# A change to a kernel

A Trainium2 kernel in Tile. Each change is traced through the code before it is run; then its result is given, and at the end why.

## The inputs

From the reference program:

~~~python
D_MODEL = 1024
BATCH = 1
SEQ = 1024
DEPTH = 1
N_MEM = 256
Q_BLOCK = 128
RMS_EPS = 1e-6
NEG_INF = -1e30
ROPE_THETA = 10000.0
POS_OFFSET_MAX = 1024
DIFF_HEADS = 8
DIFF_HALF_DIM = 32
DIFF_V_DIM = 2 * DIFF_HALF_DIM
DIFF_QK_WIDTH = DIFF_HEADS * 2 * DIFF_HALF_DIM
DIFF_WIDTH = DIFF_HEADS * DIFF_V_DIM
MLA_HEADS = 8
MLA_Q_RANK = 256
MLA_KV_RANK = 128
MLA_NOPE_DIM = 64
MLA_ROPE_DIM = 32
MLA_QK_DIM = MLA_NOPE_DIM + MLA_ROPE_DIM
MLA_V_DIM = 64
MLA_WIDTH = MLA_HEADS * MLA_V_DIM
MIX_WIDTH = DIFF_WIDTH + MLA_WIDTH
IN_SPLITS = (DIFF_QK_WIDTH,
             2 * DIFF_QK_WIDTH,
             2 * DIFF_QK_WIDTH + DIFF_WIDTH,
             2 * DIFF_QK_WIDTH + DIFF_WIDTH + MLA_Q_RANK,
             2 * DIFF_QK_WIDTH + DIFF_WIDTH + MLA_Q_RANK + MLA_KV_RANK)
IN_PROJ_WIDTH = IN_SPLITS[-1] + MLA_ROPE_DIM
MEM_HEADS = 4
MEM_HEAD_DIM = 128
MEM_WIDTH = MEM_HEADS * MEM_HEAD_DIM
N_GROUPS = 4
EXPERTS_PER_GROUP = 8
N_EXPERTS = N_GROUPS * EXPERTS_PER_GROUP
def setup_inputs(seed=0):
    out = dict(first_inputs(seed))
    for name, value in second_inputs(seed + 1).items():
        if name != "x":
            out[name + "_2"] = value
    return out
def setup_inputs(seed=0):
    import zlib
    import numpy as np
    out = dict(_drawn_inputs(seed))
    spreads = {}
    factors = {'diff_lambda_k2': 7.369,
     'norm_cross_g': 5.804,
     'norm_mem_g': 4.333,
     'b_group_router': 11.488,
     'b_expert_router': 3.342,
     'fox_q_gain_2': 7.179,
     'fox_k_gain_2': 8.0,
     'mlstm_i_bias_2': 200.0,
     'mlstm_h_gain_2': 4.057,
     'swa_q_gain_2': 8.0,
     'swa_k_gain_2': 8.0,
     'swa_sinks_2': 200.0,
     'rel_bias_2': 3.206}
    for name, (base, spread) in spreads.items():
        noise = np.random.default_rng([zlib.crc32(name.encode()), seed]).standard_normal(out[name].shape)
        drawn = base * np.exp(spread * noise) if base else spread * noise
        out[name] = jnp.asarray(drawn.astype(out[name].dtype))
    for name, factor in factors.items():
        out[name] = (out[name] * factor).astype(out[name].dtype)
    return out
~~~

## The kernel

This version passes the check below. Parts that the changes do not touch are left out, as marked.

~~~python
import math
from fractions import Fraction
from contextlib import ExitStack
import numpy as np
import concourse.bass as bass
import concourse.tile as tile
from concourse import mybir
from concourse._compat import with_exitstack
F32 = mybir.dt.float32
F32R = mybir.dt.float32r
I32 = mybir.dt.int32
U32 = mybir.dt.uint32
AF = mybir.ActivationFunctionType
OP = mybir.AluOpType
AX = mybir.AxisListType
PSUM = bass.MemoryType.PSUM
DRAM = bass.MemoryType.DRAM
P = 128
S = 1024
D = 1024
# ... lines 21 to 26 stand in the diff
PI_IN = 3.1415925
INV_FREQ = [float.fromhex(_x) for _x in (
    "0x1.0p+0", "0x1.1feb34p-1", "0x1.43d136p-2", "0x1.6c310ep-3", "0x1.99999ap-4", "0x1.ccab86p-5",
    "0x1.030dc4p-5", "0x1.235a72p-6", "0x1.47ae14p-7", "0x1.708938p-8", "0x1.9e7c6ep-9", "0x1.d22a5p-10",
    "0x1.0624dep-10", "0x1.26d42cp-11", "0x1.4b96bep-12", "0x1.74eea6p-13")]
GAINS = {}
def _gain_cols():
    col = 0
    for name, width in (
        ("norm_mix_g", 8), ("norm_cross_g", 8), ("norm_mem_g", 8), ("norm_ffn_g", 8),
        ("norm_final_g", 8), ("attn_norm_2", 8), ("ffn_norm_2", 8), ("mla_out_g", 4),
# ... lines 38 to 40 left out
    ):
        GAINS[name] = (col, width)
        col += width
    return col
NGAIN = _gain_cols()
class K:
    def __init__(self, ctx, tc, a, out):
# ... lines 48 to 50 left out
        ep = ctx.enter_context
        self.cp = ep(tc.tile_pool(name="cp", bufs=1))
        self.wp = ep(tc.tile_pool(name="wp", bufs=2))
        self.dp = ep(tc.tile_pool(name="dram", bufs=1, space=DRAM))
        self.pp = ep(tc.tile_pool(name="pp", bufs=2, space=PSUM))
    mark = staticmethod(lambda s: None)
# ... lines 57 to 59 left out
    def t(self, pool, shape, dt=F32, tag=None, bufs=None):
        return pool.tile(shape, dt, name=self.nm(tag), tag=tag, bufs=bufs)
    def ps(self, tag="mm", shape=(P, 512), bufs=None):
        return self.pp.tile(list(shape), F32, name=self.nm(tag), tag=tag, bufs=2)
    def hi(self, out, x):
        self.nc.scalar.copy(out, x)
    def lo(self, out, x, h, eng=None):
        (eng or self.nc.vector).tensor_tensor(out, x, h.bitcast(F32), op=OP.subtract)
    def load_w(self, src, kc, f):
        nc = self.nc
        out = []
        for c0 in range(0, kc, 4):
# ... lines 72 to 75 left out
            self.hi(h, raw)
            l = self.t(self.wp, [P, 4, P], F32R, tag="wlo", bufs=4)[:, :n, :f]
            self.lo(l, raw, h, nc.gpsimd)
            out += [(h[:, i], l[:, i]) for i in range(n)]
        return out
    def mm3(self, out, pairs):
        n = len(pairs)
        for i, ((lh, ll), (rh, rl)) in enumerate(pairs):
            self.nc.tensor.matmul(out, lh, rh, start=(i == 0), stop=False)
            self.nc.tensor.matmul(out, lh, rl, start=False, stop=False)
            self.nc.tensor.matmul(out, ll, rh, start=False, stop=(i == n - 1))
    def consts(self):
        nc, a, cp = self.nc, self.a, self.cp
        c = self.c = {}
        for name, shape in (("ident", [P, P]), ("ones", [P, P]), ("halves", [P, 2]), ("tri", [P, P]),
                            ("cmask", [P, P]), ("nmask", [P, P]), ("part", [P, 2]), ("stri", [P, P]), ("iota", [P, P]), ("desc", [P, 8]),
                            ("m128", [P, 7]), ("tok", [P, NB]), ("gains", [P, NGAIN])):
            c[name] = self.t(cp, shape, tag=name)
            nc.sync.dma_start(c[name], a[name])
        for name, src, m in (("identr", "ident", 1.0), ("nmaskr", "cmask", -1.0), ("nonesr", "ones", -1.0)):
            c[name] = self.t(cp, [P, P], F32R, tag=name)
            nc.vector.tensor_scalar(c[name], c[src], m, None, op0=OP.mult)
    def g(self, name, i=0):
        col, _ = GAINS[name]
        return self.c["gains"][:, col + i:col + i + 1]
    def rstd(self, pool, ss, scale, extra=1.0):
        V = self.nc.vector
        n = ss.shape[1]
        v, r, t = (self.t(pool, [P, n], tag=f"rs{x}{n}", bufs=2) for x in "vrt")
        V.tensor_scalar(v, ss, scale, EPS, op0=OP.mult, op1=OP.add)
        V.tensor_scalar(r.bitcast(I32), v.bitcast(I32), -0.5, float(0x5f3759df), op0=OP.mult, op1=OP.add)
        for e in (1.0, 1.0, extra):
            V.tensor_tensor(t, r, r, op=OP.mult)
            V.scalar_tensor_tensor(t, t, -0.5 * e, v, op0=OP.mult, op1=OP.mult)
            V.scalar_tensor_tensor(r, t, 1.5 * e, r, op0=OP.add, op1=OP.mult)
        return r
    def sums(self, sq, cols, tag):
        k = cols.shape[1]
        nb = sq.shape[1] // P
        ps = self.ps(tag)[:, :nb * k]
        for b in range(nb):
            self.nc.tensor.matmul(ps[:, b * k:(b + 1) * k], sq[:, b * P:(b + 1) * P], cols, start=(b == 0), stop=(b == nb - 1))
        return ps
    def rows(self, r, tag):
        n = r.shape[1]
        ps = self.ps(tag)[:, :n * P]
        for b in range(n):
            self.nc.tensor.transpose(ps[:, b * P:(b + 1) * P], r[:, b:b + 1].to_broadcast([P, P]), self.c["ident"])
        return ps
    def norm_part(self, pool, xs, gain, t0, w, hh, hl, half=512, sqb=3, tag="T"):
        nc = self.nc
        nch = len(xs)
        sl = slice(t0, t0 + w)
        acc = None
        for c in range(nch):
            sq = self.t(pool, [P, half], tag="sq", bufs=sqb)[:, :w]
            nc.scalar.activation(sq, xs[c][:, sl], AF.Square)
            if acc is not None:
                nc.vector.tensor_tensor(sq, sq, acc, op=OP.add)
            acc = sq
        r = self.rows(self.rstd(pool, self.sums(acc, self.c["ones"][:, 0:1], tag), 1.0 / (nch * P)), tag)
        for c in range(nch):
            if hl is None:
                nc.vector.scalar_tensor_tensor(hh[c][:, sl], xs[c][:, sl], self.g(gain, c), r, op0=OP.mult, op1=OP.mult)
                continue
            y = self.t(pool, [P, half], tag="ny", bufs=2)[:, :w]
            nc.vector.scalar_tensor_tensor(y, xs[c][:, sl], self.g(gain, c), r, op0=OP.mult, op1=OP.mult)
            self.hi(hh[c][:, sl], y)
            self.lo(hl[c][:, sl], y, hh[c][:, sl], nc.gpsimd if c % 2 else nc.vector)
    def proj_t(self, w, hh, hl, m, ntok, sink):
        kc = len(hh)
        for t0 in range(0, ntok, 512):
            n = min(512, ntok - t0)
            ps = self.ps()[:m, :n]
            self.mm3(ps, [(w[c], (hh[c][:, t0:t0 + n], hl[c][:, t0:t0 + n])) for c in range(kc)])
            sink(ps, t0, n)
# ... lines 152 to 160 left out
    def first(self):
# ... lines 162 to 168 left out
        with ExitStack() as aes:
            des = ExitStack()
            hp = des.enter_context(tc.tile_pool(name="hp", bufs=1, side="right"))
            hh, hl = ([self.t(hp, [P, S], F32R, tag=f"{n}{c}") for c in range(8)] for n in ("hh", "hl"))
            with tc.tile_pool(name="xp1", bufs=2) as xp:
                for t0 in range(0, S, 512):
                    xs = []
# ... lines 176 to 198 left out
            with tc.tile_pool(name="mlad", bufs=1, side="right") as mp:
# ... lines 200 to 220 left out
        with tc.tile_pool(name="outn", bufs=1) as np_:
# ... lines 222 to 237 left out
    def mla_norm(self, tp, mo, t0, pool=None):
# ... lines 239 to 241 left out
    def out_first(self):
        nc, tc, a = self.nc, self.tc, self.a
        with tc.tile_pool(name="mxp", bufs=1, side="right") as mp:
# ... lines 245 to 250 left out
            for c in range(8):
                nc.sync.dma_start(self.xs[c], a["xT"][c * P:(c + 1) * P, :])
                w = self.load_w(a["w_out"][0:512, c * P:(c + 1) * P], 4, P)
                def sink(ps, t0, n):
                    nc.vector.tensor_tensor(self.xs[c][:, t0:t0 + n], ps, self.xs[c][:, t0:t0 + n], op=OP.add)
# ... lines 256 to 270 left out
        ps = self.ps()[:, :2]
# ... lines 272 to 277 left out
    def latents(self, hh, hl, sp):
        nc, a = self.nc, self.a
        for f0, f in ((0, P), (P, P), (2 * P, P), (3 * P, 64)):
            w = self.load_w(a["w_lat"][:, f0:f0 + f], 8, f)
            def sink(ps, t0, n):
                y = self.t(sp, [P, 512], tag="lat", bufs=2)
                nc.scalar.copy(y[:f, :n], ps)
                nc.sync.dma_start(self.lat[f0:f0 + f, t0:t0 + n], y[:f, :n])
            self.proj_t(w, hh, hl, f, S, sink)
    def diff_proj(self, j, hh, hl, sp):
        nc, a = self.nc, self.a
        out = []
        for nmq, off in (("q", 0), ("k", 512)):
            w = self.load_w(a["w_in"][:, off + j * P:off + (j + 1) * P], 8, P)
            d = self.dp.tile([4, P, S], F32, name=self.nm("ds"))
            def sink(ps, t0, n):
                th, tl = (self.t(sp, [P, 512], F32R, tag=t, bufs=3) for t in ("qkh", "qkl"))
                if nmq == "q":
                    for h in range(2):
                        r = slice(64 * h, 64 * h + 64)
                        self.split_scaled(th[r], tl[r], ps[r], -(32 ** -0.5) * 2.0 ** (2 * j + h + 1))
                else:
                    self.hi(th, ps)
                    self.lo(tl, ps, th)
                for r, src in enumerate((th, tl, th, tl) if nmq == "q" else (th, th, tl, tl)):
                    nc.sync.dma_start(d[:, 32 * r:32 * r + 32, t0:t0 + n], src.bitcast(F32))
# ... lines 304 to 309 left out
        nc, V = self.nc, self.nc.vector
# ... lines 311 to 333 left out
                        sps = self.ps("S", (P, S), 2)
# ... lines 335 to 350 left out
        nc, a, V = self.nc, self.a, self.nc.vector
# ... lines 352 to 363 left out
        V.tensor_scalar(n, n, big, None, op0=OP.subtract)
        V.tensor_scalar(nh, n, bigger, None, op0=OP.add)
        V.tensor_scalar(nh, nh, bigger, None, op0=OP.subtract)
        V.tensor_tensor(n, n, nh, op=OP.subtract)
# ... lines 368 to 372 left out
        V.tensor_scalar(n, n, big, None, op0=OP.subtract)
# ... lines 374 to 378 left out
        V.tensor_tensor(n, n, n, op=OP.mult)
# ... lines 380 to 388 left out
                    nc.tensor.transpose(ps[:, i * P:(i + 1) * P], four[:, 4 * q + i].rearrange("p r e -> p (r e)"), self.c["ident"])
# ... lines 390 to 392 left out
    def mla_proj(self, tp):
        nc, a, V = self.nc, self.a, self.nc.vector
# ... lines 395 to 402 left out
        for t0 in range(0, S, 512):
# ... lines 404 to 408 left out
        def pair(w, sh, sl, dst, j, scale):
            th, tl = (self.t(tp, [P, S], F32R, tag=n) for n in ("mth", "mtl"))
            def sink(ps, t0, n):
                self.split_scaled(th[:, t0:t0 + n], tl[:, t0:t0 + n], ps, scale)
# ... lines 413 to 419 left out
        for tt in range(NB):
            ps = self.ps()
            sl = slice(tt * P, tt * P + P)
# ... lines 423 to 434 left out
        V.tensor_tensor(kp, kp, ks, op=OP.add)
# ... lines 436 to 440 left out
        for g in range(2):
# ... lines 442 to 445 left out
            def sink(ps, t0, n):
                z = self.t(tp, [P, 512], tag="qpz")
                V.tensor_tensor(z, ps, sin[:, t0:t0 + n], op=OP.mult)
                V.tensor_tensor(y[:, t0:t0 + n], y[:, t0:t0 + n], z, op=OP.add)
# ... lines 450 to 457 left out
        nc, c, V = self.nc, self.c, self.nc.vector
# ... lines 459 to 486 left out
    def mem_kv(self):
# ... lines 488 to 490 left out
        with tc.tile_pool(name="memp", bufs=1, side="right") as mp:
# ... lines 492 to 508 left out
            for c in range(8):
                wh, wl = self.load_wide(a["w_mem_kv"][c * P:(c + 1) * P, 512:1024])
                for i in range(2):
                    sl = slice(i * P, i * P + P)
# ... lines 513 to 516 left out
    def cross(self):
        self.mark("crossq")
        nc, tc, a, c = self.nc, self.tc, self.a, self.c
        with ExitStack() as es:
# ... lines 521 to 528 left out
            with tc.tile_pool(name="chp", bufs=1, side="right") as hp:
# ... lines 530 to 537 left out
            for t0 in range(0, S, 512):
# ... lines 539 to 541 left out
                for g in range(2):
                    pth, ptl = self.pt_chunks(sp, 8, 4)
                    for i in range(2):
                        qs = slice((2 * g + i) * P, (2 * g + i + 1) * P)
                        sps = self.ps("S", (P, S), 2)
# ... lines 547 to 552 left out
                        for h in range(4):
                            sl = slice(h * 256, (h + 1) * 256)
# ... lines 555 to 559 left out
                        o = self.ps("T")[:, :256]
# ... lines 561 to 577 left out
        nc.vector.tensor_reduce(mx, p, axis=AX.X, op=OP.max)
# ... lines 579 to 583 left out
        nc.vector.tensor_reduce(v, eq, axis=AX.X, op=OP.max)
# ... lines 585 to 589 left out
        nc.vector.tensor_reduce(mx, l, axis=AX.X, op=OP.max)
# ... lines 591 to 593 left out
        nc.vector.tensor_reduce(mx, p, axis=AX.X, op=OP.add)
# ... lines 595 to 597 left out
    def route(self, pool, rp, lg):
        nc, c = self.nc, self.c
        V = nc.vector
# ... lines 601 to 607 left out
        ep = self.softmax_small(rp, el, 8, "e")
# ... lines 609 to 613 left out
        V.tensor_tensor(den, pk[0], pk[1], op=OP.add)
        V.reciprocal(den, den)
        wt = self.t(rp, [P, NB, 2], tag="wt")
        wm = self.t(pool, [P, NB, 2], tag="wm")
        for k in range(2):
            V.tensor_tensor(wt[:, :, k:k + 1], pk[k], den, op=OP.mult)
            V.tensor_tensor(wt[:, :, k:k + 1], wt[:, :, k:k + 1], gg, op=OP.mult)
        of = [self.t(rp, [P, NB, 4, 8], tag=f"of{k}") for k in range(2)]
# ... lines 622 to 625 left out
        V.tensor_tensor(both, fl[0], fl[1], op=OP.add)
# ... lines 627 to 643 left out
        V.tensor_reduce(nv, nov, axis=AX.X, op=OP.add)
# ... lines 645 to 653 left out
        V.tensor_tensor(beg, end, nv, op=OP.subtract)
# ... lines 655 to 657 left out
        V.tensor_reduce(oe[:, 0:16], le, axis=AX.X, op=OP.add)
        V.tensor_scalar(oe[:, 0:16], oe[:, 0:16], 31.0, None, op0=OP.min)
        V.tensor_copy(oe[:, 16:17], end[:, 31:32])
        oei = self.t(pool, [P, 17], I32, tag="oei")
        V.tensor_copy(oei, oe)
        sloti = self.t(pool, [P, 2, NB], I32, tag="sloti")
# ... lines 664 to 667 left out
        for k in range(2):
            pk_, blk, pm, e, b, t = col
            V.tensor_tensor(tmp, fl[k], pos, op=OP.mult)
            V.tensor_reduce(pk_, tmp, axis=AX.X, op=OP.add)
            V.tensor_tensor(tmp, fl[k], beg[:, None, :].to_broadcast([P, NB, 32]), op=OP.mult)
            V.tensor_reduce(b, tmp, axis=AX.X, op=OP.add)
            V.tensor_tensor(ge7, pk_[:, :, None].to_broadcast([P, NB, 7]), m7[:, None, :].to_broadcast([P, NB, 7]), op=OP.is_ge)
            V.tensor_reduce(blk, ge7, axis=AX.X, op=OP.add)
# ... lines 676 to 679 left out
            V.tensor_copy(sloti[:, k], t)
# ... lines 681 to 685 left out
            for tt in range(NB):
                po = self.t(rp, [P, P], tag="po", bufs=2)
                V.tensor_scalar(po, c["iota"], pm[:, tt:tt + 1], None, op0=OP.is_equal)
                bo = self.t(rp, [P, 64], tag="bo", bufs=2)
                V.tensor_scalar(bo[:, 0:48], c["iota"][:, 0:48], b[:, tt:tt + 1], c["tok"][:, tt:tt + 1], op0=OP.is_equal, op1=OP.mult)
                V.tensor_scalar(bo[:, 48:64], c["iota"][:, 32:48], b[:, tt:tt + 1], wt[:, tt, k:k + 1], op0=OP.is_equal, op1=OP.mult)
                nc.tensor.matmul(toks, po, bo, start=(k == 0 and tt == 0), stop=(k == 1 and tt == NB - 1))
            V.tensor_scalar(t, t, -1.0, 1.0, op0=OP.mult, op1=OP.add)
            V.tensor_tensor(wm[:, :, k], wt[:, :, k], t, op=OP.mult)
        tix = self.t(pool, [P, 48], I32, tag="tix")
        V.tensor_copy(tix, toks[:, 0:48])
        ovw = self.t(pool, [P, 32], tag="ovw")
        V.tensor_copy(ovw, toks[:, 32:64])
        return sloti, wm, tix, oei, ovw
    def expert(self, ep, idx, wgu, wd, hrow):
        nc = self.nc
        xg = self.t(ep, [P, D], tag="xg", bufs=2)
        nc.gpsimd.indirect_dma_start(out=xg, out_offset=None, in_=hrow, in_offset=bass.IndirectOffsetOnAxis(ap=idx, axis=0))
        xt = self.t(ep, [P, 8, P], tag="xt", bufs=2)
        for q in range(2):
            tp = self.ps("T")
            for i in range(4):
                nc.tensor.transpose(tp[:, i * P:(i + 1) * P], xg[:, (4 * q + i) * P:(4 * q + i + 1) * P], self.c["ident"])
# ... lines 709 to 712 left out
        hid = self.t(ep, [P, 256], tag="hid", bufs=2)
        nc.scalar.activation(hid, gu[:, 0:256], AF.Silu)
        nc.vector.tensor_tensor(hid, hid, gu[:, 256:512], op=OP.mult)
        tp = self.ps("T")
        for i in range(2):
            nc.tensor.transpose(tp[:, i * P:(i + 1) * P], hid[:, i * P:(i + 1) * P], self.c["ident"])
        ht = self.t(ep, [P, 2, P], tag="ht", bufs=2)
        nc.scalar.copy(ht.rearrange("p c t -> p (c t)"), tp[:, :256])
        y = self.t(ep, [P, D], tag="y", bufs=2)
        yp = self.ps("S", (P, S), 2)
        for n in range(2):
            for c in range(2):
                nc.tensor.matmul(yp[:, n * 512:(n + 1) * 512], ht[:, c], wd[:, c, n * 512:(n + 1) * 512], start=(c == 0), stop=(c == 1))
        nc.scalar.copy(y, yp)
        return y
    def moe(self):
# ... lines 729 to 737 stand in the diff
                for t0 in range(0, S, 512):
                    self.norm_part(hp, self.xs, "norm_ffn_g", t0, 512, hf, None)
                wr = self.t(hp, [P, 8, 36], tag="wr")
                nc.sync.dma_start(wr, a["w_router"].rearrange("(c p) e -> p c e", p=P))
                br = self.t(hp, [36, 1], tag="br")
                nc.sync.dma_start(br, a["b_router"])
                lt = self.t(hp, [36, S], tag="lt")
                for t0 in range(0, S, 512):
                    ps = self.ps()[:36]
                    for i in range(8):
                        nc.tensor.matmul(ps, wr[:, i], hf[i][:, t0:t0 + 512], start=(i == 0), stop=(i == 7))
                    nc.scalar.activation(lt[:, t0:t0 + 512], ps, AF.Identity, bias=br)
                lp = self.ps()
                for tt in range(NB):
# ... lines 752 to 758 stand in the diff
                        tp = self.ps("T")
                        for i in range(4):
                            nc.tensor.transpose(tp[:, i * P:(i + 1) * P], hf[4 * q + i][:, tt * P:(tt + 1) * P], c["ident"])
                        nc.scalar.copy(row[:, q * 512:(q + 1) * 512], tp)
                    nc.sync.dma_start(hrow[tt * P:(tt + 1) * P, :], row)
            ep = es.enter_context(tc.tile_pool(name="moee", bufs=2))
            def weights(e):
                wgu = self.t(wpool, [P, 8, 512], tag="wgu", bufs=3)
                wd = self.t(wpool, [P, 2, D], tag="wd", bufs=3)
# ... lines 768 to 771 left out
            self.mark("experts")
            for e in range(32):
                wgu, wd = weights(e)
                y = self.expert(ep, tix[:, e:e + 1], wgu, wd, hrow)
                nc.sync.dma_start(yrow[e * P:(e + 1) * P, :], y)
            self.mark("overflow")
            n = nc.values_load(oei[0:1, 16:17], min_val=0, max_val=15)
            with tc.For_i(0, n, 1) as ob:
                e = nc.sync.value_load(oei[0:1, bass.ds(ob, 1)], min_val=0, max_val=31)
                wgu = self.t(wpool, [P, 8, 512], tag="wgu", bufs=3)
                wd = self.t(wpool, [P, 2, D], tag="wd", bufs=3)
                for o, name in ((0, "w_expert_gate"), (256, "w_expert_up")):
                    nc.sync.dma_start(wgu[:, :, o:o + 256], a[name][bass.ds(e, 1)].rearrange("o (c p) f -> p (o c) f", p=P))
                nc.sync.dma_start(wd, a["w_expert_down"][bass.ds(e, 1)].rearrange("o (c p) f -> p (o c) f", p=P))
                ix = self.t(ep, [P, 1], I32, tag="ovix", bufs=2)
                nc.vector.tensor_copy(ix, tix[:, bass.ds(ob + 32, 1)])
                y = self.expert(ep, ix, wgu, wd, hrow)
                ov = self.t(ep, [P, 2], tag="ov", bufs=2)
                nc.vector.tensor_copy(ov, ovw[:, bass.DynSlice(ob, 2, step=16)])
                it = self.t(ep, [P, S], tag="acc", bufs=2)
                nc.sync.dma_start(it, a["iota_s"].partition_broadcast(P))
                nc.vector.tensor_scalar(it, it, ov[:, 0:1], ov[:, 1:2], op0=OP.is_equal, op1=OP.mult)
                for i in range(8):
                    for t0 in range(0, S, 512):
# ... lines 796 to 817 stand in the diff
            for i in range(2):
                qb = 2 * g + i
                nk = (qb + 1) * P
                sps = self.ps("S", (P, S), 2)
                for k0 in range(0, nk, 512):
                    scores(sps, qb, k0, min(512, nk - k0))
                self.transp(probs(sps, qb, nk), nk, pth, ptl, i * P)
            self.pv(vs, pth, ptl, 2 * g + 2, dst[:, g * 256:(g + 1) * 256], sp)
    def pt_chunks(self, sp, nkb, bufs=3):
        n = (nkb + 3) // 4
        return tuple([self.t(sp, [P, 4, 256], F32R, tag=tag, bufs=bufs) for _ in range(n)] for tag in ("pth", "ptl"))
    def load_wide(self, src):
# ... lines 830 to 834 left out
        self.hi(h, raw)
        l = self.t(self.wp, [P, 512], F32R, tag="wlo", bufs=4)[:, :f]
        self.lo(l, raw, h, nc.gpsimd)
        return h, l
    def transp(self, p, nk, pth, ptl, off):
        nc = self.nc
        nkb = nk // P
        for k0 in range(0, nkb, 4):
            kn = min(4, nkb - k0)
            tp = self.ps("T")
            for i in range(kn):
                nc.tensor.transpose(tp[:, i * P:(i + 1) * P], p[:, (k0 + i) * P:(k0 + i + 1) * P], self.c["ident"])
            src = tp[:, :kn * P].rearrange("p (k q) -> p k q", q=P)
            h, l = (x[k0 // 4][:, :kn, off:off + P] for x in (pth, ptl))
            self.hi(h, src)
            self.lo(l, src, h)
    def pv(self, vs, pth, ptl, nkb, dst, pool):
        nc = self.nc
        o = self.ps("T")
# ... lines 854 to 861 left out
    def head_norm(self, opair, dst, gain, pool, extra, gi=0, tag="mm", tags=("hsq", 1)):
        nc = self.nc
        sq = self.t(pool, [P, S], tag=tags[0], bufs=tags[1])
        nc.scalar.activation(sq, opair, AF.Square)
        r = self.rstd(pool, self.sums(sq, self.c["halves"], tag), 1.0 / 64, extra)
        nc.vector.tensor_copy(sq.rearrange("p (b d) -> p b d", d=64), r[:, :, None].to_broadcast([P, 2 * NB, 64]))
        for t0 in range(0, S, 512):
            ps = self.ps(tag)
            for b in range(4):
                nc.tensor.transpose(ps[:, b * P:(b + 1) * P], sq[:, t0 + b * P:t0 + (b + 1) * P], self.c["ident"])
            nc.vector.scalar_tensor_tensor(dst[:, t0:t0 + 512], opair[:, t0:t0 + 512], self.g(gain, gi), ps, op0=OP.mult, op1=OP.mult)
    OFF = dict(fq=0, fk=256, fv=512, cu=772, cb=1028, cc=1284, mq=1540, mk=1796, mv=2052, mo=2316, sq=2572, sk=3084, sv=3212, gates=3340)
    def w2(self, name, j, f=P):
# ... lines 875 to 881 stand in the diff
        self.gd = self.dp.tile([4, D, S], F32, name="gd")
        self.md = self.dp.tile([2 * P, S], F32, name="mod")
        with ExitStack() as es:
            hp = es.enter_context(tc.tile_pool(name="h2p", bufs=1))
# ... lines 886 to 902 stand in the diff
                    self.gate(i, hh, hl, sp)
                self.mark("proj2")
            def three(n, j, gains, between=1):
                q = self.qk_pair(n + "q", j, hh, hl, sp, gains and gains[0], 0.125, lambda: gates(between))
                k = self.qk_pair(n + "k", j, hh, hl, sp, gains and gains[1], 1.0, lambda: gates(between))
                v = self.values(self.w2(n + "v", j), hh, hl, sp)
                gates(between)
# ... lines 910 to 913 left out
            for j in range(2):
                self.mark(f"fox{j}")
                self.fox(ap, j, d, ck)
                self.mark("proj2")
# ... lines 918 to 921 left out
            self.mark("mlstm0")
            self.mlstm(ap, 0, d, gg, cs)
            self.mark("proj2")
            d = three("m", 1, None)
            self.out_gate(1, hh, hl, sp)
            self.mark("mlstm1")
            self.mlstm(ap, 1, d, gg, cs)
            self.mark("proj2")
            kd = self.qk_pair("sk", 0, hh, hl, sp, "swa_k_gain_2", 1.0, lambda: gates(1))
            vd = self.values(self.w2("sv", 0), hh, hl, sp)
            gates(1)
            qd = [self.qk_pair("sq", 0, hh, hl, sp, "swa_q_gain_2", -0.125, lambda: gates(1))]
            sink = self.swa_sinks(ap)
            for j in range(4):
                self.mark("proj2")
                if j < 3:
                    qd.append(self.qk_pair("sq", j + 1, hh, hl, sp, "swa_q_gain_2", -0.125, lambda: gates(1)))
                self.mark(f"swa{j}")
                if j % 2 == 0:
                    ks = self.head_keys(ap, kd, j // 2)
                    vs = self.head_values(ap, vd, j // 2)
                self.swa(ap, j, qd[j], ks, vs, bd, sink)
# ... lines 944 to 949 stand in the diff
    def values(self, w, hh, hl, sp, qb=2):
        nc = self.nc
        d = self.dp.tile([P, NB, 2, P], F32, name=self.nm("vd"))
        def sink(ps, t0, n):
            vt = self.t(sp, [P, 512], tag="qkh", bufs=qb)
            nc.scalar.copy(vt, ps)
            vs = self.t(sp, [P, 4, 2, 2, 64], F32R, tag="vs", bufs=1)
            tp = self.ps()
            for i in range(4):
                nc.tensor.transpose(tp[:, i * P:(i + 1) * P], vt[:, i * P:(i + 1) * P], self.c["ident"])
            tv = tp.rearrange("p (i h d) -> p i h d", i=4, h=2)
            for h in range(2):
                dst = vs[:, :, h]
                self.hi(dst[:, :, 0], tv[:, :, h])
                self.lo(dst[:, :, 1], tv[:, :, h], dst[:, :, 0])
            nc.sync.dma_start(d[:, t0 // P:t0 // P + 4].rearrange("p t h e -> p (t h e)"), vs.rearrange("p t h a e -> p (t h a e)").bitcast(F32))
        self.proj_t(w, hh, hl, P, S, sink)
# ... lines 967 to 971 left out
    def qk_pair(self, name, j, hh, hl, sp, gain, scale, between=lambda: None):
        nc = self.nc
        f = self.t(sp, [P, S], tag="qkf", bufs=2)
        self.proj_t(self.w2(name, j), hh, hl, P, S, lambda ps, t0, n: nc.scalar.copy(f[:, t0:t0 + n], ps))
# ... lines 976 to 979 left out
        d = self.dp.tile([2, P, S], F32, name=self.nm("qkd"))
        for t0 in range(0, S, 512):
            th, tl = (self.t(sp, [P, 512], F32R, tag=t, bufs=2) for t in ("qkh", "qkl"))
            x = f[:, t0:t0 + 512]
            if scale == 1.0:
                self.hi(th, x)
                self.lo(tl, x, th)
# ... lines 987 to 1001 left out
    def row_bcast(self, dst, cols):
        nc = self.nc
        for q in range(2):
            ps = self.ps("T")
            for i in range(4):
                tt = 4 * q + i
                c = cols[:, tt] if len(cols.shape) == 3 else cols[:, tt:tt + 1].to_broadcast([P, P])
                nc.tensor.matmul(ps[:, i * P:(i + 1) * P], c, self.c["ident"], start=True, stop=True)
            nc.scalar.copy(dst[:, q * 512:(q + 1) * 512], ps)
    def small_cols(self, hh, hl, qp, sp):
        nc, a, c = self.nc, self.a, self.c
        V = nc.vector
# ... lines 1014 to 1017 left out
        self.proj_t(w, hh, hl, 12, S, lambda ps, t0, n: nc.scalar.activation(zt[:, t0:t0 + n], ps, AF.Identity, bias=bs))
        zp = self.ps()
        for tt in range(NB):
            nc.tensor.transpose(zp[:, tt * 12:tt * 12 + 12], zt[:, tt * P:(tt + 1) * P], c["ident"][0:12, 0:12])
# ... lines 1022 to 1026 left out
        V.tensor_scalar(w1, u, 2.0, None, op0=OP.add)
        V.reciprocal(w1, w1)
        V.tensor_tensor(u, u, w1, op=OP.mult)
        V.tensor_tensor(w1, u, u, op=OP.mult)
# ... lines 1031 to 1033 left out
        V.scalar_tensor_tensor(ls, e, 1.0, u, op0=OP.add, op1=OP.mult)
        V.tensor_scalar(e, z, 0.0, None, op0=OP.min)
# ... lines 1036 to 1049 left out
    def fox_decay(self, ap, sp, cs):
# ... lines 1051 to 1057 left out
        self.hi(ck, cb)
        self.lo(cl, cb, ck)
# ... lines 1060 to 1093 left out
    def out_gate(self, j, hh, hl, sp):
        nc, V = self.nc, self.nc.vector
        def sink(ps, t0, n):
            t = self.t(sp, [P, 512], tag="gate", bufs=2)
            nc.scalar.activation(t[:, :n], ps, AF.Exp, scale=-1.0)
            V.tensor_scalar(t[:, :n], t[:, :n], 1.0, None, op0=OP.add)
            V.reciprocal(t[:, :n], t[:, :n])
            nc.sync.dma_start(self.md[j * P:(j + 1) * P, t0:t0 + n], t[:, :n])
        self.proj_t(self.w2("mo", j), hh, hl, P, S, sink)
    def mlstm(self, sp, j, d, cols, cs):
        nc, c = self.nc, self.c
        V = nc.vector
# ... lines 1106 to 1141 left out
        self.head_norm(opair, opair, "mlstm_h_gain_2", sp, 1.0, gi=j, tag="T", tags=("p", 3))
        og = self.t(sp, [P, S], tag="p", bufs=3)
        nc.sync.dma_start(og, self.md[j * P:(j + 1) * P, :])
        V.tensor_tensor(opair, opair, og, op=OP.mult)
        nc.sync.dma_start(self.yd[512 + j * P:512 + (j + 1) * P, :], opair)
    def swa_bias(self, ap, sp):
        nc, a, V = self.nc, self.a, self.nc.vector
# ... lines 1149 to 1156 left out
        skew = self.dp.tile([8, P * 384], F32, name="skew")
        for h in range(8):
            ps = self.ps()[:, :384]
            nc.tensor.matmul(ps, wr[:, h], oh, start=True, stop=True)
            r = self.t(sp, [P, 512], tag="gate", bufs=2)[:, :384]
# ... lines 1162 to 1164 left out
    def swa_sinks(self, pool):
        sink1, nsink = (self.t(pool, [P, 8], tag=t, bufs=1) for t in ("sink", "nsink"))
# ... lines 1167 to 1169 left out
    def swa(self, sp, j, qd, ks, vs, bd, sinks):
        nc, c = self.nc, self.c
        V = nc.vector
        sink1, nsink = sinks
        opair = self.t(sp, [P, S], tag="opair", bufs=1)
        for h in range(2):
# ... lines 1176 to 1179 left out
            for g in range(2):
                pth, ptl = (self.t(sp, [P, 4, 256], F32R, tag=t, bufs=3).rearrange("p k (x q) -> p (k x) q", q=P) for t in ("pth", "ptl"))
                i0 = 7 * g
                sps = self.ps("S", (P, S), 2)
# ... lines 1184 to 1186 left out
                for i in range(4):
# ... lines 1188 to 1190 left out
                    o = slice(256 * (i + 1) - nk, 256 * (i + 1))
                    at.append((qb, k0 // P, o))
# ... lines 1193 to 1198 left out
                for i in range(0, 4, 2):
                    tp = self.ps("T")
                    m, first = 0, None
                    for qb, kb, o in at[i:i + 2]:
                        V.tensor_scalar(p[:, o], p[:, o], st[:, 12 + qb % 4:13 + qb % 4], None, op0=OP.mult)
                        for c0 in range(o.start, o.stop, P):
                            if first is None:
                                first = qb + kb - i0
                            nc.tensor.transpose(tp[:, m * P:(m + 1) * P], p[:, c0:c0 + P], c["ident"])
                            m += 1
                    src = tp[:, :m * P].rearrange("p (k q) -> p k q", q=P)
                    self.hi(pth[:, first:first + m], src)
                    self.lo(ptl[:, first:first + m], src, pth[:, first:first + m])
                self.band_pv(vs, pth, ptl, 4 * g, i0, opair[64 * h:64 * h + 64], sp)
        nc.sync.dma_start(self.yd[768 + j * P:768 + (j + 1) * P, :], opair)
    def band_pv(self, vs, pth, ptl, q0, i0, dst, pool):
        nc = self.nc
        o = self.ps("T")
        order = [b for b in (q0, q0 + 2, q0 - 1, q0 + 1, q0 + 3) if b >= 0]
        for i, b in enumerate(order):
            lo, hi = max(b, q0), min(b + 2, q0 + 4)
            cols, src = slice((lo - q0) * P, (hi - q0) * P), slice(lo + b - i0, hi + b - i0)
# ... lines 1221 to 1225 left out
    def conv(self, hh, hl, sp):
        nc = self.nc
        V = nc.vector
        for j in range(2):
# ... lines 1230 to 1232 left out
            self.proj_t(self.w2("cu", j), hh, hl, P, S, lambda ps, t0, n: nc.scalar.copy(z[:, 2 + t0:2 + t0 + n], ps))
            def sink(ps, t0, n):
                V.tensor_tensor(z[:, 2 + t0:2 + t0 + n], ps, z[:, 2 + t0:2 + t0 + n], op=OP.mult)
            self.proj_t(self.w2("cc", j), hh, hl, P, S, sink)
            V.tensor_scalar(y, z[:, 0:S], self.g("conv_w_2", 3 * j), None, op0=OP.mult)
            for i in (1, 2):
                V.scalar_tensor_tensor(y, z[:, i:i + S], self.g("conv_w_2", 3 * j + i), y, op0=OP.mult, op1=OP.add)
            def sink2(ps, t0, n):
# ... lines 1241 to 1254 stand in the diff
        self.x = self.t(ep(tc.tile_pool(name="xp2", bufs=1, side="right")), [P, 8, S], tag="x")
        self.xs = [self.x[:, i] for i in range(8)]
        tes, mes, yes = ExitStack(), ExitStack(), ExitStack()
        tp = tes.enter_context(tc.tile_pool(name="fft", bufs=1, side="right"))
        mp = mes.enter_context(tc.tile_pool(name="mgp", bufs=1, side="right"))
        fh = {}
        def normed(t0):
            hp = ep(tc.tile_pool(name=f"ffh{t0}", bufs=1))
            fh[t0] = [[self.t(hp, [P, 512], F32R, tag=f"{n}{i}") for i in range(8)] for n in ("hh", "hl")]
        def norm(t0):
            self.norm_part(tp, [x[:, t0:t0 + 512] for x in self.xs], "ffn_norm_2", 0, 512, *fh[t0], sqb=2)
        def gated(t0):
            hs = slice(t0, t0 + 512)
            yh, yl = ([self.t(yp, [P, 512], F32R, tag=f"{n}{i}") for i in range(10)] for n in ("yh", "yl"))
            mh, ml = ([self.t(mp, [P, 512], F32R, tag=f"{n}{i}") for i in range(8)] for n in ("mh", "ml"))
            for i in range(10):
                y = self.t(sp, [P, 512], tag="yr", bufs=2)
                nc.sync.dma_start(y, self.yd[i * P:(i + 1) * P, hs])
                self.hi(yh[i], y)
                self.lo(yl[i], y, yh[i])
            for i in range(8):
# ... lines 1276 to 1278 left out
                for b, (name, y0, n) in enumerate(branches):
                    w = self.load_w(a[name][:, i * P:(i + 1) * P], n, P)
                    ps = self.ps()
                    self.mm3(ps, [(w[c], (yh[y0 + c], yl[y0 + c])) for c in range(n)])
# ... lines 1283 to 1285 left out
                self.hi(mh[i], g[:, 0])
                self.lo(ml[i], g[:, 0], mh[i], nc.gpsimd)
            return mh, ml
        def product(t0, mh, ml):
            hs = slice(t0, t0 + 512)
            for i in range(8):
                x = self.t(mp, [P, 512], tag="xr", bufs=2)
                nc.sync.dma_start(x, self.xd[i * P:(i + 1) * P, hs])
                w = self.load_w(a["w_merge_out_2"][:, i * P:(i + 1) * P], 8, P)
                ps = self.ps()
                self.mm3(ps, [(w[c], (mh[c], ml[c])) for c in range(8)])
                nc.vector.scalar_tensor_tensor(self.xs[i][:, hs], ps, 0.5, x, op0=OP.mult, op1=OP.add)
        normed(0)
        yp = yes.enter_context(tc.tile_pool(name="myp", bufs=1))
        sp = yes.enter_context(tc.tile_pool(name="mys", bufs=1))
# ... lines 1301 to 1303 left out
        self.mark("ffnnorm")
        norm(0)
        normed(512)
        self.mark("merge")
        product(512, *m1)
        mes.close()
        self.mark("ffn")
        sp = ep(tc.tile_pool(name="ffs", bufs=2))
        first = self.ff_tiles(ep(tc.tile_pool(name="ffg0", bufs=1)), 2)
        self.ff_in(sp, 0, 2, first, fh, (0,))
        self.mark("ffnnorm")
        norm(512)
        tes.close()
        self.mark("ffn")
        self.ff_in(sp, 0, 2, first, fh, (512,))
        self.ff_out(0, 2, first)
        gp = ep(tc.tile_pool(name="ffg", bufs=1))
# ... lines 1321 to 1326 left out
    def ff_in(self, sp, f0, n, act, fh, halves):
        nc, a = self.nc, self.a
        for i in range(n):
            cols = slice((f0 + i) * P, (f0 + i + 1) * P)
            w = self.load_w(a["w_gate_2"][:, cols], 8, P)
            gs = {}
            for t0 in halves:
                gs[t0] = g = self.t(sp, [P, 512], tag="ffgate", bufs=3)
                ps = self.ps()
                self.mm3(ps, [(w[c], (fh[t0][0][c], fh[t0][1][c])) for c in range(8)])
                nc.scalar.activation(g, ps, AF.Silu)
            w = self.load_w(a["w_up_2"][:, cols], 8, P)
            for t0 in halves:
                sl = slice(t0, t0 + 512)
                g = gs[t0]
                ps = self.ps()
                self.mm3(ps, [(w[c], (fh[t0][0][c], fh[t0][1][c])) for c in range(8)])
                nc.vector.tensor_tensor(g, g, ps, op=OP.mult)
                self.hi(act[0][i][:, sl], g)
                self.lo(act[1][i][:, sl], g, act[0][i][:, sl])
    def ff_out(self, f0, n, act, out=None):
        nc = self.nc
        for i in range(8):
            w = self.load_w(self.a["w_down_2"][f0 * P:(f0 + n) * P, i * P:(i + 1) * P], n, P)
            def sink(ps, t0, m):
                sl = slice(t0, t0 + m)
                nc.vector.tensor_tensor(self.xs[i][:, sl], ps, self.xs[i][:, sl], op=OP.add)
                if out is not None:
                    nc.sync.dma_start(out[i * P:(i + 1) * P, sl], self.xs[i][:, sl])
            self.proj_t(w, *act, P, S, sink)
def layout(inp):
# ... lines 1358 to 1360 left out
    o["xT"] = ct(f["x"][0].T)
    o["memT"] = ct(f["mem"][0].T)
# ... lines 1363 to 1365 left out
    o["w_lat"] = ct(np.concatenate([lat, lat[:, 400:416], lat[:, 384:400]], axis=1))
    uq = f["w_mla_uq"][0].reshape(256, 8, 96)
    o["w_uq"] = ct(np.concatenate([uq[:, :, :64].reshape(256, 512), uq[:, :, 64:].reshape(256, 256),
                                   np.concatenate([uq[:, :, 80:], uq[:, :, 64:80]], axis=2).reshape(256, 256)], axis=1))
# ... lines 1370 to 1375 left out
    gains = np.zeros((P, NGAIN), np.float32)
# ... lines 1377 to 1413 left out
    w2 = f["w_in_2"][0]
# ... lines 1415 to 1441 left out
~~~

## The check

Each version is built for the chip and then run in the instruction-level simulator with its race detector on. The run must end, and the outputs must be finite and agree with the reference within bounds. A version can fail by a data race, a semaphore race, a deadlock, NaN or inf, wrong values, a read of memory that it has not written, or a refusal by the build. The simulator fills memory that was never written with NaN and refuses most reads of bytes that still belong to an earlier tile. Tile gives a tile its slot at its first write; tiles of one tag take their slots in the order in which the code first writes them, while other ready work may be reordered; a deadlock over slots is found when the kernel is built. The race detector takes semaphore waits and drains, with what follows from them, as order. Queue order serves between TensorE's matmuls and transposes, except in the row-tile case below; on another engine it does not order a compute instruction's write after an earlier compute instruction's read, whatever the distance. It also counts as data races, when nothing orders them, two engines on one PSUM bank and 32-partition quadrant, reads included; two matmuls from different row tiles of one tiling mode into one bank and quadrant; and two Pool instructions in which different Q7 cores both read or both write the same 16 partitions, the cores being counted from each operand's start partition. A wait on an engine's compute instruction covers its earlier compute instructions. Most reads of SBUF or PSUM bytes last written under another tensor's name are refused, padding included.

## Change 1, to the kernel above

~~~diff
--- before.py
+++ after.py
@@ -21,6 +21,7 @@
 NB = S // P
 BIG = 1e30
 EPS = 1e-6
+HALF = 6
 TWO_PI = []
 for _e in (9, 21, 33, 45):
     TWO_PI.append(math.floor((Fraction(2 * math.pi) + Fraction(2.4492935982947064e-16) - sum(map(Fraction, TWO_PI))) * 2 ** _e) / 2 ** _e)
@@ -729,9 +730,9 @@
         self.mark("moepre")
         nc, tc, a, c = self.nc, self.tc, self.a, self.c
         hrow = self.dp.tile([S, D], F32, name="hrow")
-        yrow = self.dp.tile([32 * P, D], F32, name="yrow")
+        yrow = self.yrow = self.dp.tile([32 * P, D], F32, name="yrow")
+        pool = self.xes.enter_context(tc.tile_pool(name="moep", bufs=1, side="right"))
         with ExitStack() as es:
-            pool = es.enter_context(tc.tile_pool(name="moep", bufs=1))
             wpool = es.enter_context(tc.tile_pool(name="moew", bufs=3))
             with tc.tile_pool(name="moeh", bufs=1) as hp:
                 hf = [self.t(hp, [P, S], tag=f"hf{i}") for i in range(8)]
@@ -752,7 +753,7 @@
                     nc.tensor.transpose(lp[:, tt * 36:(tt + 1) * 36], lt[:, tt * P:(tt + 1) * P], c["ident"][0:36, 0:36])
                 lg = self.t(hp, [P, NB, 36], tag="lg")
                 nc.vector.tensor_copy(lg.rearrange("p t e -> p (t e)"), lp[:, :NB * 36])
-                sloti, wt, tix, oei, ovw = self.route(pool, hp, lg)
+                *self.routes, tix, oei, ovw = self.route(pool, hp, lg)
                 for tt in range(NB):
                     row = self.t(hp, [P, D], tag="row", bufs=2)
                     for q in range(2):
@@ -796,22 +797,62 @@
                         ps = self.ps()
                         nc.tensor.matmul(ps, y[:, i * P:(i + 1) * P], it[:, t0:t0 + 512], start=True, stop=True)
                         nc.vector.tensor_tensor(self.xs[i][:, t0:t0 + 512], ps, self.xs[i][:, t0:t0 + 512], op=OP.add)
+    def combine_norm(self, tp, hh, hl):
+        nc, c, V = self.nc, self.c, self.nc.vector
+        sloti, wt = self.routes
+        g1, g2 = (c["gains"][:, GAINS[n][0]:GAINS[n][0] + 8] for n in ("norm_final_g", "attn_norm_2"))
+        g12 = self.t(tp, [P, 8], tag="g12", bufs=1)
+        V.tensor_tensor(g12, g1, g2, op=OP.mult)
+        sqg = self.t(tp, [P, 8, 2], tag="sqg", bufs=1)
+        V.memset(sqg[:, :, 0], 1.0)
+        V.tensor_tensor(sqg[:, :, 1], g1, g1, op=OP.mult)
+        first = []
+        for t0 in range(0, S, 512):
             self.mark("combine")
-            for tt in range(NB):
-                acc = self.t(ep, [P, D], tag="acc", bufs=2)
+            ss = self.ps()[:, :8]
+            for i in range(4):
+                tt = t0 // P + i
+                acc = self.t(tp, [P, D], tag="acc", bufs=2)
                 ys = []
                 for k in range(2):
-                    yg = self.t(ep, [P, D], tag="yg", bufs=4)
-                    nc.gpsimd.indirect_dma_start(out=yg, out_offset=None, in_=yrow, in_offset=bass.IndirectOffsetOnAxis(ap=sloti[:, k, tt:tt + 1], axis=0))
+                    yg = self.t(tp, [P, D], tag="yg", bufs=6)
+                    nc.gpsimd.indirect_dma_start(out=yg, out_offset=None, in_=self.yrow, in_offset=bass.IndirectOffsetOnAxis(ap=sloti[:, k, tt:tt + 1], axis=0))
                     ys.append(yg)
                 nc.scalar.activation(acc, ys[0], AF.Copy, scale=wt[:, tt, 0:1])
-                nc.vector.scalar_tensor_tensor(acc, ys[1], wt[:, tt, 1:2], acc, op0=OP.mult, op1=OP.add)
+                V.scalar_tensor_tensor(acc, ys[1], wt[:, tt, 1:2], acc, op0=OP.mult, op1=OP.add)
                 for q in range(2):
-                    tp = self.ps("T")
-                    for i in range(4):
-                        nc.tensor.transpose(tp[:, i * P:(i + 1) * P], acc[:, (4 * q + i) * P:(4 * q + i + 1) * P], c["ident"])
+                    ps = self.ps("T")
+                    for n in range(4):
+                        nc.tensor.transpose(ps[:, n * P:(n + 1) * P], acc[:, (4 * q + n) * P:(4 * q + n + 1) * P], c["ident"])
                     xv = self.x[:, 4 * q:4 * q + 4, tt * P:(tt + 1) * P]
-                    nc.vector.tensor_tensor(xv, tp.rearrange("p (c t) -> p c t", t=P), xv, op=OP.add)
+                    V.tensor_tensor(xv, ps.rearrange("p (c t) -> p c t", t=P), xv, op=OP.add)
+                sq = self.t(tp, [P, 8, P], tag="sq", bufs=2)
+                nc.scalar.activation(sq, self.x[:, :, tt * P:(tt + 1) * P], AF.Square)
+                for n in range(8):
+                    nc.tensor.matmul(ss[:, 2 * i:2 * i + 2], sq[:, n], sqg[:, n], start=(i == 0 and n == 0), stop=(i == 3 and n == 7))
+            self.mark("norm2")
+            s1, s2 = (ss.rearrange("p (b k) -> p k b", k=2)[:, k] for k in range(2))
+            r1 = self.t(tp, [P, 4], tag="r1", bufs=2)
+            V.tensor_copy(r1, self.rstd(tp, s1, 1.0 / D))
+            first.append(r1)
+            t = self.t(tp, [P, 4], tag="ssr", bufs=2)
+            V.tensor_tensor(t, s2, r1, op=OP.mult)
+            V.tensor_tensor(t, t, r1, op=OP.mult)
+            r = self.t(tp, [P, 4], tag="r12", bufs=2)
+            V.tensor_tensor(r, self.rstd(tp, t, 1.0 / D), r1, op=OP.mult)
+            r = self.rows(r, "T")
+            sl = slice(t0, t0 + 512)
+            for n in range(8):
+                y = self.t(tp, [P, 512], tag="ny", bufs=3)
+                V.scalar_tensor_tensor(y, self.xs[n][:, sl], g12[:, n:n + 1], r, op0=OP.mult, op1=OP.mult)
+                self.hi(hh[n][:, sl], y)
+                self.lo(hl[n][:, sl], y, hh[n][:, sl], nc.gpsimd if n % 2 else V)
+        for t0, r1 in zip((0, 512), first):
+            r = self.rows(r1, "T")
+            for n in range(8):
+                y = self.t(tp, [P, 512], tag="ny", bufs=3)
+                V.scalar_tensor_tensor(y, self.xs[n][:, t0:t0 + 512], self.g("norm_final_g", n), r, op0=OP.mult, op1=OP.mult)
+                nc.sync.dma_start(self.xd[n * P:(n + 1) * P, t0:t0 + 512], y)
     def attend(self, sp, scores, probs, vs, dst, bufs=3):
         for g in range(4):
             pth, ptl = self.pt_chunks(sp, 2 * g + 2, bufs)
@@ -875,7 +916,6 @@
         o = self.OFF[name] + j * P
         return self.load_w(self.a["w_in_2"][:, o:o + f], 8, f)
     def second_mix(self):
-        self.mark("norm2")
         nc, tc, a, c = self.nc, self.tc, self.a, self.c
         self.xd = self.dp.tile([D, S], F32, name="xd")
         self.yd = self.dp.tile([1280, S], F32, name="yd")
@@ -886,17 +926,16 @@
             hh = [self.t(hp, [P, S], F32R, tag=f"hh{i}") for i in range(8)]
             hl = [self.t(hp, [P, S], F32R, tag=f"hl{i}") for i in range(8)]
             with tc.tile_pool(name="h2t", bufs=2) as tp:
-                for t0 in range(0, S, 512):
-                    self.norm_part(tp, self.xs, "norm_final_g", t0, 512, self.xs, None)
-                    for i in range(8):
-                        nc.sync.dma_start(self.xd[i * P:(i + 1) * P, t0:t0 + 512], self.xs[i][:, t0:t0 + 512])
-                    self.norm_part(tp, self.xs, "attn_norm_2", t0, 512, hh, hl)
+                self.combine_norm(tp, hh, hl)
             self.xes.close()
             sp = es.enter_context(tc.tile_pool(name="d2s", bufs=1))
+            self.mark("gates")
+            for i in range(HALF):
+                self.gate(i, hh, hl, sp, (0,))
             ap = es.enter_context(tc.tile_pool(name="a2s", bufs=2))
             self.mark("proj2")
             cs, z = self.small_cols(hh, hl, ap, sp)
-            left = iter(range(32))
+            left = iter(range(HALF, 32))
             def gates(n):
                 self.mark("gates")
                 for _, i in zip(range(n), left):
@@ -944,6 +983,8 @@
             self.mark("conv")
             self.conv(hh, hl, sp)
             gates(32)
+            for i in range(HALF):
+                self.gate(i, hh, hl, sp, (512,))
             self.mark("merge")
             self.dbg("y", self.yd)
         self.merge()
@@ -1241,14 +1282,18 @@
                 V.tensor_tensor(y[:, t0:t0 + n], ps, y[:, t0:t0 + n], op=OP.mult)
             self.proj_t(self.w2("cb", j), hh, hl, P, S, sink2)
             nc.sync.dma_start(self.yd[256 + j * P:256 + (j + 1) * P, :], y)
-    def gate(self, n, hh, hl, sp):
+    def gate(self, n, hh, hl, sp, halves=(0, 512)):
         nc = self.nc
         i, b = n // 4, n % 4
         def sink(ps, t0, m):
             g = self.t(sp, [P, 512], tag="gate", bufs=2)
             nc.scalar.copy(g[:, :m], ps)
             nc.sync.dma_start(self.gd[b, i * P:(i + 1) * P, t0:t0 + m], g[:, :m])
-        self.proj_t(self.w2("gates", b * 8 + i), hh, hl, P, S, sink)
+        w = self.w2("gates", b * 8 + i)
+        for t0 in halves:
+            ps = self.ps()
+            self.mm3(ps, [(w[c], (hh[c][:, t0:t0 + 512], hl[c][:, t0:t0 + 512])) for c in range(8)])
+            sink(ps, t0, 512)
     def merge(self):
         nc, tc, a, ep = self.nc, self.tc, self.a, self.ctx.enter_context
         branches = (("w_fox_out_2", 0, 2), ("w_conv_out_2", 2, 2), ("w_mlstm_out_2", 4, 2), ("w_swa_out_2", 6, 4))
~~~

### Trace

1. The hunks, in order.
   - `HALF = 6` is a new constant.
   - `moe`: `yrow` is also kept as `self.yrow`. Pool `moep` moves from the local stack to `self.xes`, on the right side.
   - `*self.routes, tix, oei, ovw = self.route(...)` keeps two route tiles on the object.
   - `combine_norm` replaces the combine loop and both norms. It adds tags `g12`, `sqg`, `acc`, `yg`, `sq`, `r1`, `ssr`, `r12`, `ny`, plus the `rs*4` tags of `rstd`. In PSUM it uses `mm` for `ss` and `T` for the rest.
   - `second_mix` calls it, then runs gates 0 to 5 on the first half early. The gate iterator now starts at 6, and the second halves run after `gates(32)`.
   - `gate` takes `halves` and replaces `proj_t` with its own loop.

2. Do the kept tiles outlive `moe`? `route` ends `return sloti, wm, tix, oei, ovw`, so the star takes `[sloti, wm]`. Both come from `pool` (`self.t(pool, [P, 2, NB], I32, tag="sloti")`, `self.t(pool, [P, NB, 2], tag="wm")`), not from `rp`, which is closed. `pool` closes at `self.xes.close()`, which follows `combine_norm`. The 17-wide `oei` and `tix` are used inside `moe` only.

3. Is the pool order a proper stack? `xes.close()` runs while `h2p` is open on the left, as before, which fits the `x` tile being on the right; its opening line is left out. `moep` goes above it on the right and is popped first. `h2t` has already closed on the left.

4. Space is compared with the old `moe` peak, which also held `x`, `moep`, `cp` and `wp`. The old extra was `moew` at 3·16 + 3·8 = 72 KiB, and `moee` with `xg` 8, `xt` 8, `hid` 2, `ht` 2, `y` 8, `acc` 8 and `yg` 16, or 52 KiB, 124 in all. The new peak has `h2p` at 16·4 = 64 KiB and `h2t` with `acc` 8, `yg` 24, `sq` 8, `ny` 6 and small columns, about 47 KiB, or 111 in all. That is lower by about 13 KiB, so space is no concern there.

5. `ss` accumulation. `ss = self.ps()[:, :8]` is one 2 KiB bank. At i=0, n=0 `start` is true, and it clears the bits of the whole bank; columns 0:2 are written. n=1..7 add. At i=1, n=0 the write goes to columns 2:4, whose bits are clear, so it overwrites and sets them. At i=3, n=7 columns 6:8 finish. Does a later `start` wipe an earlier block? None follows within the tile, and the transposes between go to `T` banks. This is the Trainium skill's PSUM idiom: first_mm on the first matmul only, with disjoint columns.

6. Matmul shapes: `sq[:, n]` is 128 features by 128 tokens and `sqg[:, n]` is 128 by 2, so the output is 128 tokens by 2, holding Σx² and Σ(g1·x)². `sqg[:, :, 0]` is memset to 1.0 and `[:, :, 1]` is written from `g1`, so all 16 columns are written before the first matmul. `g1` and `g2` are 8 columns wide each, as GAINS says.

7. Is the algebra the same? The old path normalised to z = x·g1·r1, then normalised z. Here Σz² = r1²·s2, made by the two multiplications of `t` by `r1`. The scale is 1/D = 1/1024, equal to the old 1/(nch·P), and EPS is inside `rstd` both times. `r12` = r2·r1, so `y` = x·g1·g2·r1·r2, the old hh input. The final loop gives x·g1·r1 into `xd`. `self.xs` is no longer overwritten in place, so the second pass reads the true x in both halves; every combine is written before it.

8. Operand legality. `s1` and `s2` are stride-2 [P,4] views of PSUM. `rstd` reads `s1` alone, and `tensor_tensor(t, s2, r1)` has one PSUM input. `scalar_tensor_tensor(y, xs, g, r)` has one PSUM tensor. The GpSimd `lo` takes `y`, `hh` and `hl`, all SBUF. The `Square` activation writes [P,8,P] from a matching view.

9. Slots. `r1` has two buffers, and `first` keeps exactly two, for t0=0 and 512. `rs*4` has two slots and two calls per half; the first result is copied to `r1`, and the second is consumed by the `r12` product. The third call, at t0=512, needs slot 0 of `rsr4`, whose last reader is the copy at t0=0, already issued. `mm`: `ss` for 0 and 512 take two slots and nothing else in the loop uses `mm`. `T`: the `rows` tile is released after its eight readers, none of which waits on a later `T`. `yg` uses two of six per tile and `acc` one of two. No cycle appears.

10. Engine order. `sq` on ScalarE reads `x` after VectorE's add, the matmul follows it, VectorE reads `ss` after the last matmul, and `hi` precedes `lo`. All are accesses to Tile tiles, so semaphores are generated. The removed in-place norm took its waits with it, but its readers now read `x` directly. The gathers read `self.yrow`, the same DRAM tile, after the writes of `moe`, the overflow loop included; that loop adds to `self.xs` before the combine adds.

11. Pool instructions: `lo` starts at partition 0 with full height on each operand, so each Q7 core touches its own 16 partitions.

12. Gates. Early: i=0..5, halves (0,). Then 6..31 whole, from `left` and `gates(32)`. Last: 0..5, halves (512,). Each row block of `gd` is written at both 0:512 and 512:1024 exactly once. Is gate 0's second half still before the merge? It is printed before `self.merge()`, with `hh`, `hl` and `sp` still open.

13. `gate` body: `self.ps()` is [P,512], with `mm3` over 8 chunks and `sink(ps, t0, 512)`; this equals `proj_t` with m=128, n=512. Weights are loaded once per call, before the loop. Tag `gate` in `d2s` keeps [P,512] and two buffers. `d2s` may take addresses of `h2t`; the `xd` DMAs reading `ny` are accessors that its release waits for.

14. Names: the loops over `n` and `k` in `combine_norm` do not overwrite `i` or `tt` before their uses. `t = self.t(...)` is a local and does not hide the method. `self.xd` is made before the call.

15. Weighing: no fault came up. The riskiest new access is the shared `ss` bank with its single `start`, closed by `start=(i == 0 and n == 0)` and disjoint column pairs. The next is the longer life of `sloti` and `wm`, closed by the `xes` pool. Left-out lines, chiefly the opening of `xes`, leave a small doubt. The version is expected to pass.

Verdict before the run: it passes the check (chance of passing: 88 in 100).

### Result

The version passed the check.

## Why change 1 passed

A near version deadlocked:

~~~text
DeadlockException: Deadlock detected!
Tile rsr4_2897_11871 (needed by I-11874, InstTensorScalarPtr from kernel.py::107) is waiting for a slot of tag 'rsr4' of pool 'h2t' (bufs=2); all of that tag's slots are held by rsr4_2850_11650, rsr4_2892_11853.
Tile mm_2948_12078 (needed by I-12079, InstMatmult from kernel.py::85) is waiting for a slot of tag 'mm' of pool 'pp' (bufs=2); all of that tag's slots are held by mm_2932_11998, mm_2940_12038.
Tile whi_2959_12148 (needed by I-12149, InstTensorCopy from kernel.py::66) is waiting for a slot of tag 'whi' of pool 'wp' (bufs=4); all of that tag's slots are held by whi_2943_12068, whi_2946_12074, whi_2951_12108, whi_2954_12114.
[cut]
~~~

From that version to this one:

~~~diff
--- before.py
+++ after.py
@@ -833,5 +833,6 @@
             self.mark("norm2")
             s1, s2 = (ss.rearrange("p (b k) -> p k b", k=2)[:, k] for k in range(2))
-            r1 = self.rstd(tp, s1, 1.0 / D)
+            r1 = self.t(tp, [P, 4], tag="r1", bufs=2)
+            V.tensor_copy(r1, self.rstd(tp, s1, 1.0 / D))
             first.append(r1)
             t = self.t(tp, [P, 4], tag="ssr", bufs=2)
~~~

The place most easily broken is the lifetime of `r1`. `first` keeps it for each half until the closing loop, while `rstd` writes its result into `rsr4`, which has two slots. `V.tensor_copy(r1, self.rstd(tp, s1, 1.0 / D))` moves the kept value into tag `r1`, where two buffers match the two entries of `first`, so each `rsr4` tile is free after its copy or product.

The near version kept the `rstd` tile itself. Its calls are two per half: the first stays held, the second is freed by the `r12` product, the third takes that slot and stays held. The fourth finds none. The message agrees: `rsr4_2897_11871` waits while `rsr4_2850_11650` and `rsr4_2892_11853` hold the slots, likely `r1` of the two halves.

Their last readers, the transposes of `rows(r1, "T")`, write tiles of tag `T` that the code writes after `rows(r, "T")` of the second half, which needs the fourth result. Tiles of one tag are first written in code order, by the stated Tile rule, so the cycle closes. The `mm` and `whi` waits are likely consequences. The build found this, so nothing reached a chip.

The trace in hindsight. Step 9 decided it: it set two `r1` buffers against the two entries of `first`, and freed each `rsr4` tile by the copy or the `r12` product. That is exactly where the near version deadlocked.

The recount agrees: 72 and 52 KiB make 124, and 64 plus about 47 make 111; eight matmuls for each of four blocks fill columns 0:8 with one `start`.

Step 3 rested on the left-out opening of `xes` and `x`. The pass settles that the build accepts the pool order and the space, and that the shared `ss` bank and the reordered norm give values within bounds in the simulator. It does not settle behaviour on the chip; not run.

To carry over. When a helper returns a tile from a tag with few slots and a change keeps that result across further calls, count the calls made before its last reader, and check whether that reader comes behind those calls through another tag's write order.
